# Four-layer transformer with pool, attention and Fourier mixers and routed experts

A Trainium2 kernel in raw Bass, and a series of changes to it. Each change is traced through the code, then its result is given.

The kernel runs four layers over two sequences of 128 tokens. Each layer has a norm, one of three mixers, a second norm, a router and an expert loop. Every engine has its own program, and counting semaphores order the engines; the sync engine streams expert weights into a ring of `RAW` slots, and the scalar and vector engines split them into `w_hi` and `w_lo` in a ring of `RING` slots. The tensor engine gathers tokens, runs the gate, up and down products and combines the results through the eight PSUM banks of `ps`, which the scalar and vector engines empty. The router writes a round count to `rounds`, and the sync, scalar, vector and tensor engines each load it to set their own trip counts, while `base` carries the running number of trips into the semaphore thresholds.

## The inputs

The reference program's inputs, by name, type and shape:

~~~text
x_prompt: float32 [1, 128, 1024]
x_sample: float32 [1, 128, 1024]
cache_k: float32 [1, 1, 128, 16, 64]
cache_v: float32 [1, 1, 128, 16, 64]
c: float32 [1, 1024]
c_ctx: float32 [1024]
ada_w: float32 [4, 1024, 6144]
ada_b: float32 [4, 6144]
norm1_g: float32 [4, 1024]
norm2_g: float32 [4, 1024]
pool_w: float32 [2, 4, 256, 256]
pool_scale: float32 [2, 1024]
attn_wqkv: float32 [1, 1024, 3072]
attn_wo: float32 [1, 1024, 1024]
attn_rpb: float32 [1, 16, 15, 31]
fourier_w: float32 [1, 1024, 1024]
router_w: float32 [1024, 16]
router_b: float32 [16]
moe_w_gate: float32 [4, 16, 1024, 512]
moe_w_up: float32 [4, 16, 1024, 512]
moe_w_down: float32 [4, 16, 512, 1024]
final_norm_g: float32 [1024]
~~~

## The kernel

This version passes the check below. Parts that the changes do not touch are left out, as marked.

~~~python
from contextlib import ExitStack
import numpy as np
import concourse.bass as bass
from concourse import mybir
F32 = mybir.dt.float32
F32R = mybir.dt.float32r
I32 = mybir.dt.int32
ALU = mybir.AluOpType
ACT = mybir.ActivationFunctionType
AX_X = mybir.AxisListType.X
P = 128
D = 1024
DB = D // P
SEQ = 128
NSEQ = 2
T = NSEQ * SEQ
DEPTH = 4
HEADS = 16
HD = 64
PAIRS = HEADS // 2
E = 16
GROUP = 4
NG = E // GROUP
F = 512
FB = F // P
SLOTS = 64
MAX_ROUNDS = T // SLOTS
EPS = 1e-6
SCALE = HD ** -0.5
GRID_W = 64
WIN_ROWS, WIN_COLS = 8, 16
MASKED = -1e30
BLOCKS = [("gu", 0), ("gu", 1), ("dn", 0), ("gu", 2), ("dn", 1), ("gu", 3), ("dn", 2), ("dn", 3)]
UNITS = [(kind, e, i) for kind, e in BLOCKS for i in range(DB if kind == "gu" else FB)]
NU = len(UNITS)
FIRST = {b: UNITS.index((b[0], b[1], 0)) for b in BLOCKS}
END = {b: FIRST[b] + (DB if b[0] == "gu" else FB) - 1 for b in BLOCKS}
RAW = 6
PAIR_LOADS = NU // 2
RING = 4
RAW_CREDIT = 2 * RAW
AFTER_GATE_UP = {END[("gu", e)] + 1: e for e in range(GROUP)}
AFTER_HIDDEN = {END[("gu", 0)] + 3: 0, END[("dn", 0)] + 2: 1, END[("dn", 1)] + 2: 2, END[("dn", 2)] + 2: 3}
AFTER_DOWN = {END[("dn", e)] + 1: e for e in range(GROUP - 1)}
ADA_COLS = 6 * D // (NG * 4)
ADA_NB = ADA_COLS // P
ADA_CHUNKS = 16
NB_MOD = 6 * DB
C_IDENT, C_TRI, C_ONES, C_HALVES, C_IOTA = 0, 128, 256, 384, 448
C_LIMITS, C_BEFORE, C_AFTER, C_END = 576, 579, 595, 611
WM_COLS = 256
WM_RING = 3
# ... lines 53 to 84 left out
def build(nc, x_prompt, x_sample, cache_k, cache_v, c, c_ctx, ada_w, ada_b, norm1_g, norm2_g, pool_w,
# ... lines 86 to 89 left out
    with ctx:
        def sb(name, shape, dt=F32, stack=ctx):
            return stack.enter_context(nc.sbuf_tensor(name, shape, dt))
        def sem(name):
            return ctx.enter_context(nc.semaphore(name))
# ... lines 95 to 106 left out
        pcoef = sb("pcoef", [P, DB, NSEQ])
        ms = sb("ms", [P, T])
        rstd = sb("rstd", [P, T])
        newton = sb("newton", [P, T])
        posx = sb("posx", [P, MAX_ROUNDS * NG, NSEQ, GROUP])
        gx = sb("gx", [P, NG, NSEQ, GROUP])
        rounds = sb("rounds", [P, DEPTH], I32)
        credit = sb("credit", [P, 2])
        ident = const[:, C_IDENT:C_IDENT + P]
        tri = const[:, C_TRI:C_TRI + P]
        ones = const[:, C_ONES:C_ONES + P]
        halves = const[:, C_HALVES:C_HALVES + SLOTS]
        iota = const[:, C_IOTA:C_IOTA + P]
        limits = const[:, C_LIMITS:C_LIMITS + 3]
# ... lines 121 to 192 left out
        ps = ctx.enter_context(nc.psum_tensor("ps", [P, 8, 512], F32))
        B_G, B_U, B_Y, B_T, B_A, B_M = 0, 1, 2, 4, 5, 7
        bias_dram = nc.dram_tensor("bias_rows", [HEADS, 3, P], F32, kind="Internal").ap()
# ... lines 196 to 275 left out
        KINDS = [l % 3 for l in range(DEPTH)]
        N_FIRST_LOADS = 13
        WM_TILES = [("qkv", i) for i in range(12)] + [("wo", i) for i in range(4)] + [("four", i) for i in range(4)]
        WM_AT = {t: n for n, t in enumerate(WM_TILES)}
        KC_AFTER = [32, 80, 96, 128]
        def quarter(t, q):
            return t[:, 2 * q:2 * q + 2, :]
        def per_token(v, q):
            return v[:, 2 * q:2 * q + 2, :].unsqueeze(3).to_broadcast([P, 2, NSEQ, SEQ])
        def by_seq(t):
            return t.rearrange("p d (s t) -> p d s t", s=NSEQ)
        def mod(l, n):
            return mods[:, l, n * DB:(n + 1) * DB, :]
        block = ctx.enter_context(nc.Block())
        @block.sync
        def _(sp):
            def load_ada(layer, chunk, slot):
                sp.dma_start(ada_in[:, slot, :, :],
                             ada_w[layer].rearrange("(b p) n -> p b n", p=P)[:, :, bass.ds(chunk * ADA_COLS, ADA_COLS)]
                             ).then_inc(s_ada_in[slot], 16)
            def load_units(l, e, q):
                kind, _, i = UNITS[2 * q]
                slot = q % RAW
                if kind == "gu":
                    rows = slice(i * P, (i + 2) * P)
                    for n, w in enumerate((moe_w_gate, moe_w_up)):
                        sp.dma_start(raw[:, slot, :, n * F:(n + 1) * F],
                                     w[l, e, rows, :].rearrange("(b p) f -> p b f", p=P)).then_inc(s_raw[slot], 16)
                else:
                    for n in range(2):
                        sp.dma_start(raw[:, slot, n, :],
                                     moe_w_down[l, e, (i + n) * P:(i + n + 1) * P, :]).then_inc(s_raw[slot], 16)
            for chunk in range(ADA_CHUNKS):
                if chunk >= 2:
                    sp.wait_ge(s_ada, chunk - 1)
                load_ada(0, chunk, chunk % 2)
            base = 0
            for l in range(DEPTH):
                def group(k):
                    it = base + k
                    g = k & (NG - 1)
                    def ada_chunk(j):
                        if l == DEPTH - 1:
                            return
                        sp.wait_ge(s_ada, ADA_CHUNKS - 1 + 4 * it + j)
                        sp.sem_inc(s_issue, 1)
                        load_ada(l + 1, g * 4 + j, j % 2)
                    ada_chunk(0)
                    ada_chunk(1)
                    for q in range(PAIR_LOADS):
                        if q == 14:
                            ada_chunk(2)
                        if q == 18:
                            ada_chunk(3)
                        sp.wait_ge(s_lo, it * NU + 2 * q + 2)
                        sp.sem_inc(s_issue, 1)
                        load_units(l, g * GROUP + UNITS[2 * q][1], q)
                with sp.Fori(0, NG) as k:
                    group(k)
                sp.wait_ge(s_rounds, l + 1)
                n = sp.value_load(rounds[0:1, l:l + 1], min_val=1, max_val=MAX_ROUNDS)
                with sp.If(n > 1):
                    with sp.Fori(NG, n * NG) as k:
                        group(k)
                base = sp.snap(base + n * NG)
            sp.wait_ge(s_yts, 4)
            sp.dma_start(y_prompt[0], xio[:, 0, :]).then_inc(s_out, 16)
            sp.dma_start(y_sample[0], xio[:, 1, :]).then_inc(s_out, 16)
            sp.wait_ge(s_out, 32)
        @block.gpsimd
        def _(pool):
            nc.gpsimd.memset(credit[:, 0:1], 0.0).then_inc(s_lo, RAW_CREDIT)
            nc.gpsimd.memset(credit[:, 1:2], 0.0).then_inc(s_unit, RING)
            loads = [
                (const[:, :], k_base),
                (vrow[0:8, 0, :], c_ctx.rearrange("(b p) -> b p", p=P)),
                (vrow[8:16, 0, :], c.rearrange("a (b p) -> (a b) p", p=P)),
                (vrow[16:48, 0, :], norm1_g.rearrange("l (b p) -> (l b) p", p=P)),
                (vrow[48:80, 0, :], norm2_g.rearrange("l (b p) -> (l b) p", p=P)),
                (vrow[80:88, 0, :], final_norm_g.rearrange("(b p) -> b p", p=P)),
# ... lines 356 to 366 left out
            def weight_tile(name, i):
                n = WM_AT[(name, i)]
                if n >= WM_RING:
                    pool.wait_ge(s_wmu, n - WM_RING + 1)
                src = {"qkv": attn_wqkv, "wo": attn_wo, "four": fourier_w}[name][0]
                pool.dma_start(wm[:, n % WM_RING, :, :],
                               src.rearrange("(b p) n -> p b n", p=P)[:, :, i * WM_COLS:(i + 1) * WM_COLS]
                               ).then_inc(s_wm[n % WM_RING], 16)
            for l in range(DEPTH):
                pool.wait_ge(s_xq, 4 * (2 * l) + 4)
                if KINDS[l] == 0:
                    j = l // 3
                    if l == 0:
                        pool.wait_ge(s_vecs, 2)
                    pool.dma_start(kpool[:, :, :], k_pool).then_inc(s_kc, 16)
                    pool.dma_start(wp[:, :, :, :], pool_w[j].rearrange("g (b p) d -> p g b d", p=P)).then_inc(s_kc, 16)
                    nc.gpsimd.memset(zpad[:, :, :, 0:8], 0.0).then_inc(s_pz, 1)
                    nc.gpsimd.memset(zpad[:, :, :, 136:144], 0.0).then_inc(s_pz, 1)
                elif KINDS[l] == 1:
                    for i in range(3):
# ... lines 387 to 407 left out
                    pool.wait_ge(s_kts, 4)
                    pool.dma_start(new_cache_k[0, 0].rearrange("m h d -> m (h d)"), knew[:, :]).then_inc(s_kv, 16)
                    pool.wait_ge(s_qkve, 6)
                    pool.wait_ge(s_qkvo, 6)
                    pool.dma_start(new_cache_v[0, 0].rearrange("m h d -> m (h d)"), vtok[:, 0, :]).then_inc(s_kv, 16)
                    pool.wait_ge(s_kv, 32)
                else:
                    pool.dma_start(kfour[:, :], k_four).then_inc(s_kc, 16)
                    for i in range(4):
                        weight_tile("four", i)
                pool.wait_ge(s_tok, 4 * (l + 1))
                nc.gpsimd.memset(hT[:, :, :], 0.0).then_inc(s_acc0, 1)
        @block.scalar
        def _(ac):
            ac.wait_ge(s_vecs, 1)
            nc.scalar.activation(cact[:, :, :], cond.rearrange("p (s b) -> p s b", s=NSEQ), ACT.Silu).then_inc(s_cact, 1)
            def norm(n):
                for q in range(4):
                    ac.wait_ge(s_xq, 4 * n + q + 1)
                    if n == 0 and q == 0:
                        ac.wait_ge(s_xt, 4)
                    nc.scalar.activation(quarter(work, q), quarter(xT, q), ACT.Square).then_inc(s_sq, 1)
                ac.wait_ge(s_ms, n + 1)
                nc.scalar.activation(rstd[:, :], ms[:, :], ACT.Sqrt).then_inc(s_rt, 1)
            def router(l):
                if KINDS[l] == 1:
                    ac.wait_ge(s_kv, 32)
                ac.wait_ge(s_lg, l + 1)
                nc.scalar.activation(r_sc[:, :, :], ps[:, B_M, 0:2 * E].rearrange("p (s e) -> p s e", s=NSEQ),
                                     ACT.Sigmoid).then_inc(s_sig, 1)
                for b in range(4):
                    ac.wait_ge(s_tok, 4 * l + b + 1)
                    nc.scalar.activation(h_hi[:, b // 2, (b % 2) * 512:(b % 2 + 1) * 512], ps[:, b, :],
                                         ACT.Copy).then_inc(s_thi, 1)
            def mixer_attention():
                for t in range(0, 12, 2):
                    ac.wait_ge(s_wmu, t + 1)
                    bank = ps[:, t % 4, :]
                    if t < 8:
# ... lines 447 to 483 left out
            for l in range(DEPTH):
                norm(2 * l)
                if KINDS[l] == 1:
                    mixer_attention()
                if KINDS[l] == 2:
                    mixer_fourier()
                norm(2 * l + 1)
                router(l)
                ac.wait_ge(s_rounds, l + 1)
                n = ac.value_load(rounds[0:1, l:l + 1], min_val=1, max_val=MAX_ROUNDS)
                with ac.Fori(0, n * NG) as k:
                    it = ac.snap(base + k)
                    it8 = ac.snap(it * 8)
                    it48 = ac.snap(it * NU)
                    def split_hi(u):
                        slot = (u // 2) % RAW
                        if u % 2 == 0:
                            ac.wait_ge(s_raw[slot], it * (32 * PAIR_LOADS // RAW) + 32 * (u // 2 // RAW + 1))
                        ac.wait_ge(s_unit, it48 + (u + 1))
                        nc.scalar.activation(w_hi[:, u % RING, :], raw[:, slot, u % 2, :], ACT.Copy).then_inc(s_hi, 1)
                    def output_hi(e):
                        for b in range(2):
                            if b == 0:
                                ac.wait_ge(s_unit, it48 + (RING + END[("dn", e)] + 1))
                                if e == 0:
                                    ac.wait_ge(s_gcs, it + 1)
                                if e >= 2:
                                    ac.wait_ge(s_comb, it8 + 4)
                            nc.scalar.activation(y_hi[:, e % 2, b * 512:(b + 1) * 512], ps[:, B_Y + b, :], ACT.Copy,
                                                 scale=gcol[:, e:e + 1]).then_inc(s_yhi, 1)
                    for db in range(0, DB, 2):
                        ac.wait_ge(s_ga, it8 + (db + 1))
                        nc.scalar.activation(
                            xg[:, db, :, :].rearrange("p e (h s) -> p h e s", h=2),
                            ps[:, B_A, :].rearrange("p (h e s) -> p h e s", h=2, e=GROUP), ACT.Copy).then_inc(s_gev, 1)
                    for b in range(2):
                        ac.wait_ge(s_oht, it * 2 + (b + 1))
                        nc.scalar.activation(onehotT[:, 2 * b:2 * b + 2, :], ps[:, B_A + b, :].rearrange(
                            "p (e t) -> p e t", e=2), ACT.Copy).then_inc(s_ohs, 1)
                    for u in range(NU):
                        split_hi(u)
                        if u in AFTER_GATE_UP:
                            e = AFTER_GATE_UP[u]
                            ac.wait_ge(s_unit, it48 + (RING + END[("gu", e)] + 1))
                            ac.wait_ge(s_turn, it * GROUP + e)
                            for b in range(2):
                                nc.scalar.activation(gu[:, b * F:(b + 1) * F], ps[:, B_G + b, :], ACT.Copy).then_inc(s_gus, 1)
                        if u in AFTER_HIDDEN:
                            e = AFTER_HIDDEN[u]
                            ac.wait_ge(s_turn, it * GROUP + (e + 1))
                            ac.wait_ge(s_prod, it * GROUP + e)
                            nc.scalar.activation(sg[:, :], ps[:, B_T, 0:FB * SLOTS], ACT.Silu).then_inc(s_silu, 1)
                        if u in AFTER_DOWN:
                            output_hi(AFTER_DOWN[u])
                    output_hi(GROUP - 1)
                base = ac.snap(base + n * NG)
            norm(2 * DEPTH)
# ... lines 541 to 544 left out
        def _(v):
            links = [0]
            def link(ins):
                links[0] += 1
                ins.then_inc(s_link, 1)
                v.wait_ge(s_link, links[0])
            v.wait_ge(s_rows, 1)
            v.tensor_copy(vecs[:, :], ps[:, 4, 0:104]).then_inc(s_vecs, 1)
            v.wait_ge(s_rows, 3)
            v.tensor_copy(adab[:, :], ps[:, 5, 0:192]).then_inc(s_vecs, 1)
            for q in range(4):
                v.wait_ge(s_xt, q + 1)
                v.tensor_copy(quarter(xT, q), ps[:, q, :].rearrange("p (d t) -> p d t", d=2)).then_inc(s_xq, 1)
            v.wait_ge(s_vecs, 2)
            def store_ada(layer, nb, count):
                m = mods[:, layer, :, :].rearrange("p n s -> p (n s)")[:, bass.ds(nb * 2, ADA_NB * 2)]
                bb = adab[:, layer * NB_MOD:(layer + 1) * NB_MOD][:, bass.ds(nb, ADA_NB)]
                v.wait_ge(s_ada, count)
                v.tensor_tensor(m.rearrange("p (n s) -> p n s", s=NSEQ),
                                ps[:, B_M, 0:2 * ADA_NB].rearrange("p (n s) -> p n s", s=NSEQ),
                                bb.unsqueeze(2).to_broadcast([P, ADA_NB, NSEQ]), ALU.add).then_inc(s_adas, 1)
            for chunk in range(ADA_CHUNKS):
                store_ada(0, chunk * ADA_NB, chunk + 1)
            def norm(n, gain, scale, shift):
                v.wait_ge(s_ss, n + 1)
                v.tensor_scalar(ms[:, :], ps[:, B_M, 0:T], 1.0 / D, EPS, ALU.mult, ALU.add).then_inc(s_ms, 1)
                g2 = gain.unsqueeze(2).to_broadcast([P, DB, NSEQ])
                if scale is None:
                    link(v.tensor_copy(amul[:, :, :], g2))
                else:
                    link(v.scalar_tensor_tensor(amul[:, :, :], scale, 1.0, g2, ALU.add, ALU.mult))
                v.wait_ge(s_rt, n + 1)
                link(v.reciprocal(rstd[:, :], rstd[:, :]))
                link(v.tensor_tensor(newton[:, :], rstd[:, :], rstd[:, :], ALU.mult))
                link(v.tensor_tensor(newton[:, :], newton[:, :], ms[:, :], ALU.mult))
                link(v.tensor_scalar(newton[:, :], newton[:, :], -0.5, 1.5, ALU.mult, ALU.add))
                link(v.tensor_tensor(rstd[:, :], rstd[:, :], newton[:, :], ALU.mult))
                r2 = rstd[:, :].unsqueeze(1).to_broadcast([P, 2, T])
                for q in range(4):
                    v.tensor_tensor(quarter(hT, q), quarter(xT, q), r2, ALU.mult).then_inc(s_n1, 1)
                last = s_hq if shift is None else s_n2
                for q in range(4):
                    h = by_seq(quarter(hT, q))
                    v.wait_ge(s_n1, 4 * n + q + 1)
                    v.tensor_tensor(h, h, per_token(amul, q), ALU.mult).then_inc(last, 1)
                if shift is not None:
                    for q in range(4):
                        h = by_seq(quarter(hT, q))
                        v.wait_ge(s_n2, 4 * n + q + 1)
                        v.tensor_tensor(h, h, per_token(shift, q), ALU.add).then_inc(s_hq, 1)
            def residual(src, coef, q):
                for d in range(2):
                    for s in range(NSEQ):
                        x = xT[:, 2 * q + d, s * SEQ:(s + 1) * SEQ]
                        ins = v.scalar_tensor_tensor(x, src(d, s), coef[:, 2 * q + d, s:s + 1], x, ALU.mult, ALU.add)
                ins.then_inc(s_xq, 1)
            def residual_from_banks(done, before, coef, first_bank):
                for q in range(4):
                    v.wait_ge(done, before + q + 1)
                    bank = ps[:, first_bank + q, :]
                    residual(lambda d, s: bank[:, (2 * d + s) * SEQ:(2 * d + s + 1) * SEQ], coef, q)
# ... lines 606 to 630 left out
            def mixer_attention(l):
# ... lines 632 to 646 left out
                def scale_bias_max(hp):
# ... lines 648 to 659 left out
                    link(v.tensor_reduce(mstat[:, par, 0, 1:4:2], soft[:, par, :, P:3 * P], AX_X, ALU.max))
                    v.tensor_scalar(mstat[:, par, 1, :], mstat[:, par, 0, :], -1.0, None, ALU.mult).then_inc(s_max, 1)
                def normalise(hp):
                    par = hp % 2
# ... lines 664 to 679 left out
                copy_output(PAIRS - 1)
                residual_from_banks(s_wmu, WM_AT[("wo", 0)], mod(l, 2), 0)
            def mixer_fourier(l):
                for b in range(1, 8, 2):
                    v.wait_ge(s_f1, b + 1)
                    v.tensor_copy(ftok[:, b // 4, b % 4, :], ps[:, b, :]).then_inc(s_f1o, 1)
                residual_from_banks(s_wmu, WM_AT[("four", 0)], mod(l, 2), 0)
            def router(l):
                v.wait_ge(s_sig, l + 1)
                sc = r_sc[:, :, :]
                link(v.tensor_tensor(r_sel[:, :, :].rearrange("p (s g) e -> p s (g e)", s=NSEQ), sc,
                                     rb[:, :].unsqueeze(1).to_broadcast([P, NSEQ, E]), ALU.add))
                sel = r_sel[:, :, :]
                at = 0
                for i in range(3):
                    m = 3 - i
                    ins = v.tensor_tensor(r_pair[:, :, at:at + m], sel[:, :, i:i + 1].to_broadcast([P, NSEQ * NG, m]),
                                          sel[:, :, i + 1:4], ALU.add)
                    at += m
                link(ins)
                gs = r_gs[:, :, :].rearrange("p s g -> p (s g)")
                link(v.tensor_reduce(gs, r_pair[:, :, :], AX_X, ALU.max))
                def rank(out, val, n):
                    vi = val.unsqueeze(3).to_broadcast([P, n, 4, 4])
                    vj = val.unsqueeze(2).to_broadcast([P, n, 4, 4])
                    ge = r_ge[:, 0:n, :].rearrange("p n (i j) -> p n i j", i=4)
                    gt = r_gt[:, 0:n, :].rearrange("p n (i j) -> p n i j", i=4)
                    v.tensor_tensor(ge, vj, vi, ALU.is_ge)
                    link(v.tensor_tensor(gt, vj, vi, ALU.is_gt))
                    v.tensor_tensor(r_ge[:, 0:n, :], r_ge[:, 0:n, :], before.unsqueeze(1).to_broadcast([P, n, 16]), ALU.mult)
                    link(v.tensor_tensor(r_gt[:, 0:n, :], r_gt[:, 0:n, :], after.unsqueeze(1).to_broadcast([P, n, 16]), ALU.mult))
                    link(v.tensor_tensor(r_ge[:, 0:n, :], r_ge[:, 0:n, :], r_gt[:, 0:n, :], ALU.add))
                    link(v.tensor_reduce(out, ge, AX_X, ALU.add))
                best = r_best[:, :]
                rank(best.rearrange("p (s g) -> p s g", s=NSEQ), r_gs[:, :, :], NSEQ)
                link(v.tensor_scalar(best, best, 0.0, None, ALU.is_equal))
                rank(r_rank[:, :, :], sel, NSEQ * NG)
                link(v.tensor_scalar(r_rank[:, :, :], r_rank[:, :, :], 2.0, None, ALU.is_lt))
                mask = r_mask[:, :, :]
                v.tensor_tensor(mask.rearrange("p s (g e) -> p (s g) e", e=GROUP), r_rank[:, :, :],
                                best.unsqueeze(2).to_broadcast([P, NSEQ * NG, GROUP]), ALU.mult).then_inc(s_mask, 1)
                v.wait_ge(s_mask, l + 1)
                link(v.tensor_tensor(r_w[:, :, :], sc, mask, ALU.mult))
                link(v.tensor_reduce(r_den[:, :], r_w[:, :, :], AX_X, ALU.add))
                link(v.reciprocal(r_den[:, :], r_den[:, :]))
                for s in range(NSEQ):
                    v.tensor_scalar(gx[:, :, s, :], r_w[:, s, :].rearrange("p (g e) -> p g e", g=NG),
                                    r_den[:, s:s + 1], None, ALU.mult)
                for b in range(4):
                    v.wait_ge(s_thi, 4 * l + b + 1)
                    piece = (slice(None), b // 2, slice((b % 2) * 512, (b % 2 + 1) * 512))
                    v.tensor_tensor(h_lo[piece], ps[:, b, :], h_hi[piece].bitcast(F32), ALU.subtract).then_inc(s_tlo, 1)
                v.wait_ge(s_pos, l + 1)
                pm = r_pm[:, :, :, :]
                link(v.scalar_tensor_tensor(pm.rearrange("p s g e -> p s (g e)"),
                                            ps[:, B_M, 0:2 * E].rearrange("p (s e) -> p s e", s=NSEQ),
                                            1.0, mask, ALU.add, ALU.mult))
                for r in range(MAX_ROUNDS):
                    v.tensor_scalar(posx[:, r * NG:(r + 1) * NG, :, :], pm.rearrange("p s g e -> p g s e"),
                                    -1.0 - SLOTS * r, None, ALU.add)
                link(v.tensor_reduce(r_cnt[:, 0:1], ps[:, B_M, 2 * E:3 * E], AX_X, ALU.max))
                link(v.tensor_tensor(r_cnt[:, 1:4], r_cnt[:, 0:1].to_broadcast([P, 3]), limits, ALU.is_gt))
                link(v.tensor_reduce(r_cnt[:, 4:5], r_cnt[:, 1:4], AX_X, ALU.add))
                v.tensor_scalar(rounds[:, l:l + 1], r_cnt[:, 4:5], 1.0, None, ALU.add).then_inc(s_rounds, 1)
                v.wait_ge(s_rounds, l + 1)
            base = 0
            for l in range(DEPTH):
                norm(2 * l, n1g[:, l * DB:(l + 1) * DB], mod(l, 1), mod(l, 0))
                (mixer_pool, mixer_attention, mixer_fourier)[KINDS[l]](l)
                norm(2 * l + 1, n2g[:, l * DB:(l + 1) * DB], mod(l, 4), mod(l, 3))
                router(l)
                n = v.value_load(rounds[0:1, l:l + 1], min_val=1, max_val=MAX_ROUNDS)
                v.wait_ge(s_acc0, l + 1)
                with v.Fori(0, n * NG) as k:
                    it = v.snap(base + k)
                    it8 = v.snap(it * 8)
                    it48 = v.snap(it * NU)
                    g = v.snap(k & (NG - 1))
                    v.wait_ge(s_gc, it)
                    pos = posx[:, :, :, :].rearrange("p k s e -> p (k s e)")[:, bass.ds(k * 8, 8)]
                    v.tensor_tensor(onehot[:, :, :, :].rearrange("p s e c -> p (s e) c"),
                                    iota.unsqueeze(1).to_broadcast([P, 8, P]),
                                    pos.unsqueeze(2).to_broadcast([P, 8, P]), ALU.is_equal).then_inc(s_oh, 1)
                    v.tensor_copy(gsel[:, :, :].rearrange("p s e -> p (s e)"),
                                  gx[:, :, :, :].rearrange("p g s e -> p (g s e)")[:, bass.ds(g * 8, 8)]).then_inc(s_oh, 1)
                    def ada(j):
                        if l < DEPTH - 1:
                            store_ada(l + 1, g * (4 * ADA_NB) + j * ADA_NB, it * 4 + (ADA_CHUNKS + j + 1))
                    def split_lo(u):
                        v.wait_ge(s_hi, it48 + (u + 1))
                        v.tensor_tensor(w_lo[:, u % RING, :], raw[:, (u // 2) % RAW, u % 2, :],
                                        w_hi[:, u % RING, :].bitcast(F32), ALU.subtract).then_inc(s_lo, 1)
                    def output_lo(e):
                        for b in range(2):
                            v.wait_ge(s_yhi, it8 + (2 * e + b + 1))
                            piece = (slice(None), e % 2, slice(b * 512, (b + 1) * 512))
                            v.scalar_tensor_tensor(y_lo[piece], ps[:, B_Y + b, :], gcol[:, e:e + 1],
                                                   y_hi[piece].bitcast(F32), ALU.mult, ALU.subtract).then_inc(s_ylo, 1)
                    def add_up(pair):
                        for q in range(4):
                            v.wait_ge(s_comb, it8 + (4 * pair + q + 1))
                            h = quarter(hT, q)
                            v.tensor_tensor(h, h, ps[:, B_A + q % 2, :].rearrange("p (d t) -> p d t", d=2),
                                            ALU.add).then_inc(s_acc, 1)
                    ada(0)
                    for db in range(1, DB, 2):
                        v.wait_ge(s_ga, it8 + (db + 1))
                        v.tensor_copy(xg[:, db, :, :].rearrange("p e (h s) -> p h e s", h=2),
                                      ps[:, B_A + 1, :].rearrange("p (h e s) -> p h e s", h=2, e=GROUP)).then_inc(s_god, 1)
                    v.wait_ge(s_gc, it + 1)
                    v.tensor_copy(gcol[:, :], ps[:, B_Y, 0:GROUP]).then_inc(s_gcs, 1)
                    for u in range(NU):
                        split_lo(u)
                        if u == END[("gu", 0)] + 1:
                            ada(1)
                        if u in AFTER_HIDDEN:
                            e = AFTER_HIDDEN[u]
                            v.wait_ge(s_silu, it * GROUP + (e + 1))
                            v.tensor_tensor(act[:, :], sg[:, :], ps[:, B_T, FB * SLOTS:2 * FB * SLOTS],
                                            ALU.mult).then_inc(s_prod, 1)
                            v.wait_ge(s_prod, it * GROUP + (e + 1))
                            v.wait_ge(s_unit, it48 + (RING + (END[("dn", e - 1)] + 1 if e else 0)))
                            a3 = act[:, :].rearrange("p (b s) -> p b s", b=FB)
                            v.tensor_copy(a_hl[:, :, 0:SLOTS], a3).then_inc(s_ahi, 1)
                            v.wait_ge(s_ahi, it * GROUP + (e + 1))
                            v.tensor_tensor(a_hl[:, :, SLOTS:2 * SLOTS], a3, a_hl[:, :, 0:SLOTS].bitcast(F32),
                                            ALU.subtract).then_inc(s_alo, 1)
# ... lines 807 to 810 left out
                        if u == NU - 2:
                            ada(2)
                    output_lo(GROUP - 1)
                    ada(3)
                    add_up(1)
                base = v.snap(base + n * NG)
                v.wait_ge(s_acc, base * 8)
                for q in range(4):
                    residual(lambda d, s: hT[:, 2 * q + d, s * SEQ:(s + 1) * SEQ], mod(l, 5), q)
            norm(2 * DEPTH, fing, None, None)
        @block.tensor
        def _(pe):
            pe.wait_ge(s_load, 16 * N_FIRST_LOADS)
            pe.transpose(ps[:, 4, 0:104], vrow[0:104, 0, :], ident[0:104, 0:104]).then_inc(s_rows, 1)
            for i in range(2):
                pe.transpose(ps[:, 5, 96 * i:96 * (i + 1)], vrow[0:96, 1 + i, :], ident[0:96, 0:96]).then_inc(s_rows, 1)
            for q in range(4):
                for d in range(2):
                    for s in range(NSEQ):
                        mm = pe.transpose(ps[:, q, (2 * d + s) * SEQ:(2 * d + s + 1) * SEQ],
                                          xio[:, s, (2 * q + d) * P:(2 * q + d + 1) * P], ident)
                mm.then_inc(s_xt, 1)
# ... lines 833 to 843 left out
            def norm(n):
                for b in range(DB):
                    if b % 2 == 0:
                        pe.wait_ge(s_sq, 4 * n + b // 2 + 1)
                    mm = pe.matmul(ps[:, B_M, 0:T], ones, work[:, b, :], start=(b == 0), stop=(b == DB - 1))
                mm.then_inc(s_ss, 1)
            def router(l):
                n = 2 * l + 1
                for s in range(NSEQ):
                    for b in range(DB):
                        if s == 0 and b % 2 == 0:
                            pe.wait_ge(s_hq, 4 * n + b // 2 + 1)
                        mm = pe.matmul(ps[:, B_M, s * E:(s + 1) * E], hT[:, b, s * SEQ:(s + 1) * SEQ], rw[:, b, :],
                                       start=(b == 0), stop=(b == DB - 1))
                mm.then_inc(s_lg, 1)
                for b in range(4):
                    s, half = b // 2, b % 2
                    for i in range(4):
                        mm = pe.transpose(ps[:, b, i * P:(i + 1) * P], hT[:, 4 * half + i, s * SEQ:(s + 1) * SEQ], ident)
                    mm.then_inc(s_tok, 1)
                pe.wait_ge(s_mask, l + 1)
                pe.matmul(ps[:, B_M, 0:E], tri, r_mask[:, 0, :], start=True, stop=True)
                pe.matmul(ps[:, B_M, E:2 * E], ones, r_mask[:, 0, :], start=True, stop=False)
                pe.matmul(ps[:, B_M, E:2 * E], tri, r_mask[:, 1, :], start=False, stop=True)
                pe.matmul(ps[:, B_M, 2 * E:3 * E], ones, r_mask[:, 0, :], start=True, stop=False)
                pe.matmul(ps[:, B_M, 2 * E:3 * E], ones, r_mask[:, 1, :], start=False, stop=True).then_inc(s_pos, 1)
# ... lines 870 to 878 left out
            def mixer_attention(l):
# ... lines 880 to 928 left out
                def turn(hp):
                    pe.wait_ge(s_prob, hp + 1)
                    if hp >= 1:
                        pe.wait_ge(s_pts, hp)
                    for e in range(2):
                        for i in range(3):
                            mm = pe.transpose(ps[:, 4 + e, i * P:(i + 1) * P], soft[:, hp % 2, e, i * P:(i + 1) * P], ident)
                    mm.then_inc(s_pt2, 1)
# ... lines 937 to 956 left out
                out_project("wo", oT, 0)
            def out_project(name, src, first_bank):
                for i in range(4):
                    n = WM_AT[(name, i)]
                    pe.wait_ge(s_wm[n % WM_RING], 16 * (n // WM_RING + 1))
                    for d in range(2):
                        for b in range(DB):
                            mm = pe.matmul(ps[:, first_bank + i, d * T:(d + 1) * T], wm[:, n % WM_RING, b, d * P:(d + 1) * P],
                                           src[:, b, :], start=(b == 0), stop=(b == DB - 1))
                    mm.then_inc(s_wmu, 1)
            def mixer_fourier(l):
                pe.wait_ge(s_kc, KC_AFTER[l])
# ... lines 969 to 981 left out
                            out = ps[:, g, (2 * d + s) * SEQ:(2 * d + s + 1) * SEQ]
                            pe.matmul(out, ftok[:, s, g, d * P:(d + 1) * P], kfour[:, 0:P], start=True, stop=False)
                            mm = pe.matmul(out, ftok[:, s, g, 256 + d * P:256 + (d + 1) * P], kfour[:, P:2 * P],
                                           start=False, stop=True)
                    mm.then_inc(s_f2, 1)
                pe.wait_ge(s_f2s, 4)
                out_project("four", fT, 0)
            base = 0
            for l in range(DEPTH):
                if l > 0:
                    pe.wait_ge(s_adas, base * 4 + ADA_CHUNKS)
                else:
                    pe.wait_ge(s_adas, ADA_CHUNKS)
                norm(2 * l)
                (mixer_pool, mixer_attention, mixer_fourier)[KINDS[l]](l)
                norm(2 * l + 1)
                pe.wait_ge(s_ms, 2 * l + 2)
                router(l)
                pe.wait_ge(s_rounds, l + 1)
                pe.wait_ge(s_tlo, 4 * l + 4)
                n = pe.value_load(rounds[0:1, l:l + 1], min_val=1, max_val=MAX_ROUNDS)
                with pe.Fori(0, n * NG) as k:
                    it = pe.snap(base + k)
                    it4 = pe.snap(it * 4)
                    it8 = pe.snap(it * 8)
                    it48 = pe.snap(it * NU)
                    def ada(j):
                        if l < DEPTH - 1:
                            ada_chunk(j % 2, it * 32 + 16 * (ADA_CHUNKS // 2 + j // 2 + 1), it4 + (ADA_CHUNKS + j))
                    def gather():
                        pe.wait_ge(s_oh, it * 2 + 2)
                        for db in range(DB):
                            if db < 2:
                                pe.wait_ge(s_acc, it8)
                            elif db % 2 == 0:
                                pe.wait_ge(s_gev, it4 + db // 2)
                            else:
                                pe.wait_ge(s_god, it4 + db // 2)
                            for half, h in enumerate((h_hi, h_lo)):
                                for s in range(NSEQ):
# ... lines 1022 to 1025 left out
                        for e in range(GROUP):
                            if e == 0:
                                pe.wait_ge(s_gev, it4 + 4)
                            if e == 2:
                                pe.wait_ge(s_god, it4 + 4)
                            for s in range(NSEQ):
                                at = (e % 2) * T + s * SEQ
                                mm = pe.transpose(ps[:, B_A + e // 2, at:at + SEQ], onehot[:, s, e, :].bitcast(F32), ident)
                            if e % 2:
                                mm.then_inc(s_oht, 1)
                        pe.wait_ge(s_ylo, it8)
                        for e in range(GROUP):
                            for s in range(NSEQ):
                                mm = pe.matmul(ps[:, B_Y, e:e + 1], onehot[:, s, e, :].bitcast(F32), gsel[:, s, e:e + 1],
                                               start=(s == 0), stop=(s == NSEQ - 1))
                        mm.then_inc(s_gc, 1)
                    def gate_up(e):
                        if e == 0:
                            pe.wait_ge(s_gev, it4 + 4)
                            pe.wait_ge(s_god, it4 + 4)
                        pe.wait_ge(s_gus, it8 + 2 * e)
                        for b in range(DB):
                            u = FIRST[("gu", e)] + b
                            pe.wait_ge(s_lo, it48 + (u + 1 + RAW_CREDIT))
                            for w, first in ((w_hi, True), (w_lo, False)):
                                for n2 in range(2):
                                    mm = pe.matmul(ps[:, B_G + n2, :], xg[:, b, e, :], w[:, u % RING, n2 * F:(n2 + 1) * F],
                                                   start=(b == 0 and first), stop=(b == DB - 1 and not first))
                            mm.then_inc(s_unit, 1)
                    def turn(e):
                        pe.wait_ge(s_gus, it8 + (2 * e + 2))
                        pe.wait_ge(s_prod, it4 + e)
                        for i in range(2 * FB):
                            mm = pe.matmul(ps[:, B_T, i * SLOTS:(i + 1) * SLOTS], gu[:, i * P:(i + 1) * P], halves,
                                           start=True, stop=True)
                        mm.then_inc(s_turn, 1)
                    def down(e):
                        pe.wait_ge(s_alo, it4 + (e + 1))
                        pe.wait_ge(s_ylo, it8 + 2 * e)
                        if e == 0:
                            pe.wait_ge(s_gcs, it + 1)
                        for b in range(FB):
                            u = FIRST[("dn", e)] + b
                            pe.wait_ge(s_lo, it48 + (u + 1 + RAW_CREDIT))
                            for w, first in ((w_hi, True), (w_lo, False)):
                                for n2 in range(2):
                                    mm = pe.matmul(ps[:, B_Y + n2, :], a_hl[:, b, :], w[:, u % RING, n2 * 512:(n2 + 1) * 512],
                                                   start=(b == 0 and first), stop=(b == FB - 1 and not first))
                            mm.then_inc(s_unit, 1)
                    def combine(pair):
                        pe.wait_ge(s_ylo, it8 + (4 * pair + 4))
                        if pair == 0:
                            pe.wait_ge(s_ohs, it * 2 + 2)
                        for q in range(4):
                            c = 4 * pair + q
                            if c >= 2:
                                pe.wait_ge(s_acc, it8 + (c - 1))
                            for d in range(2):
                                n2 = 0
                                for e in range(2):
                                    for y in (y_hi, y_lo):
                                        mm = pe.matmul(ps[:, B_A + q % 2, d * T:(d + 1) * T],
                                                       y[:, e, (2 * q + d) * P:(2 * q + d + 1) * P],
# ... lines 1089 to 1112 left out
            for b in range(4):
                s, half = b // 2, b % 2
                for i in range(4):
                    if s == 0:
                        pe.wait_ge(s_hq, 4 * 2 * DEPTH + (4 * half + i) // 2 + 1)
                    mm = pe.transpose(ps[:, b, i * P:(i + 1) * P], hT[:, 4 * half + i, s * SEQ:(s + 1) * SEQ], ident)
                mm.then_inc(s_yt, 1)
_INS = ["x_prompt", "x_sample", "cache_k", "cache_v", "c", "c_ctx", "ada_w", "ada_b", "norm1_g", "norm2_g", "pool_w",
        "pool_scale", "attn_wqkv", "attn_wo", "attn_rpb", "fourier_w", "router_w", "router_b", "moe_w_gate", "moe_w_up",
        "moe_w_down", "final_norm_g"]
_OUTS = [((1, 128, 1024), "float32"), ((1, 128, 1024), "float32"),
         ((1, 1, 128, 16, 64), "float32"), ((1, 1, 128, 16, 64), "float32")]
def kernel(**inputs):
# ... lines 1126 to 1133 left out
    for name, a in given.items():
        arrays[f"in_{name}_dram"] = a
        args.append(nc.dram_tensor(f"in_{name}_dram", a.shape, _mybir.dt.from_np(a.dtype), kind="ExternalInput").ap())
    for i, (shape, dtype) in enumerate(_OUTS):
        dt = _mybir.dt.from_np(_np.dtype(dtype))
        args.append(nc.dram_tensor(f"out_{i}_dram", shape, dt, kind="ExternalOutput").ap())
# ... lines 1140 to 1143 left out
~~~

## The check

Each version is built for the chip and then run in the instruction-level simulator with its race detector on. The run must end, and the outputs must be finite and agree with the reference within bounds. A version can fail by a data race (a PSUM bank conflict among them), a semaphore race, a deadlock, NaN or inf, wrong values, a read of memory that it has not written, or a refusal by the build. The simulator fills memory that was never written with NaN and refuses most reads of bytes that still belong to an earlier tile.

## Change 1, to the kernel above

~~~diff
--- before.py
+++ after.py
@@ -683,7 +683,7 @@
                 for b in range(1, 8, 2):
                     v.wait_ge(s_f1, b + 1)
                     v.tensor_copy(ftok[:, b // 4, b % 4, :], ps[:, b, :]).then_inc(s_f1o, 1)
-                residual_from_banks(s_wmu, WM_AT[("four", 0)], mod(l, 2), 0)
+                residual_from_banks(s_wmu, WM_AT[("four", 0)], mod(l, 2), 4)
             def router(l):
                 v.wait_ge(s_sig, l + 1)
                 sc = r_sc[:, :, :]
@@ -985,7 +985,7 @@
                                            start=False, stop=True)
                     mm.then_inc(s_f2, 1)
                 pe.wait_ge(s_f2s, 4)
-                out_project("four", fT, 0)
+                out_project("four", fT, 4)
             base = 0
             for l in range(DEPTH):
                 if l > 0:
~~~

The change moves the Fourier output projection from PSUM banks 0 to 3 to banks 4 to 7, in `out_project` and in the `residual_from_banks` call of `mixer_fourier`. Two things are to be checked: whether the `ftok` copies out of banks 4 to 7 finish before `out_project` overwrites those banks, and whether the residual's read of bank 7 finishes before the next `norm` writes `B_M`.

The vector engine copies banks 5 and 7 with `v.tensor_copy(ftok[:, b // 4, b % 4, :], ps[:, b, :])`. The second-stage matmuls take `ftok` as operand and stand before `pe.wait_ge(s_f2s, 4)`, and `out_project` follows in program order. The projection comes behind the consumers of the copies, so this place does not decide.

With first bank 4, quarter 3 of the residual reads bank 7, which is `B_M`. The Fourier layer has l = 2, so the next `norm` has n = 5, and its first matmul into `ps[:, B_M, 0:T]` waits for `s_sq` at 21. The scalar engine raises `s_sq` to 21 once `s_xq` is 21. Twenty of those increments are older, so 21 shows only that quarter 0 is done.

The vector engine may still have quarters 1 to 3 ahead while the tensor engine writes bank 7. The Trainium skill's page "PSUM — Partial Sum Buffer" calls such a pair in one bank and quadrant a collision, and the matmul also overwrites columns that quarter 3 needs. The two accesses race.

Verdict: it fails with a data race.

Result: the version failed with a data race.

~~~text
PsumBankConflict: PSUM bank conflict (core 0): DVE READ(ps) and the earlier PE WRITE(ps) both use PSUM bank 7, partitions 0-31, and nothing orders them: the earlier instruction is PE instruction #4522 and engine DVE is only synchronized with PE instructions through #4521. Two engines may not access one 2048-byte PSUM bank within the same 32-partition quadrant at the same time, reads included and whether or not their bytes overlap (here partitions 0-127 on PE and 0-127 on DVE): the bank is one single-ported RAM per partition and the hardware does not arbitrate. On trn2 the NEFF runs to completion and NRT reports TRAINIUM_NC_ERROR_TYPE_PSUM_COLLISION (NRT_EXEC_COMPLETED_WITH_ERR, code 1004), a colliding read can return corrupted data and a colliding Activation or DVE write is mostly dropped; measured for every pairing of a PE write, an Activation read or write and a DVE read or write in one block, clean across quadrants and across banks. Order the two with a semaphore wait, or put them on different banks. (neuron-cc's scheduler fences such pairs, in a pass concourse does not run; Tile serializes the accesses to each PSUM bank.)
[cut]
~~~

## Change 2, to the kernel above

~~~diff
--- before.py
+++ after.py
@@ -985,7 +985,7 @@
                                            start=False, stop=True)
                     mm.then_inc(s_f2, 1)
                 pe.wait_ge(s_f2s, 4)
-                out_project("four", fT, 0)
+                out_project("four", fT, 4)
             base = 0
             for l in range(DEPTH):
                 if l > 0:
~~~

The change makes the Fourier `out_project` call write PSUM banks 4 to 7, and leaves the vector engine's `residual_from_banks` call at first bank 0. Two things are to be checked: whether the banks that `residual_from_banks` reads hold the finished projection of `fT`, and whether the earlier readers of banks 4 to 7 are done before `out_project` writes them.

The second stage of the transform writes `out = ps[:, g, (2 * d + s) * SEQ:(2 * d + s + 1) * SEQ]`, so the unprojected result lies in banks 0 to 3. The projection now writes `ps[:, first_bank + i, d * T:(d + 1) * T]` in banks 4 to 7 and raises `s_wmu` from 16 to 20. The residual waits for 17 to 20, yet reads banks 0 to 3. Its waits count the projection while its operands are the transform before `fourier_w`, in the same column layout. The product with `fourier_w` never reaches `xT`.

Banks 4 to 7 were read by the `ftok` copies, whose values the second-stage matmuls consume ahead of `out_project`. The next writer of bank 7 is `norm` on the tensor engine itself, and the residual no longer reads there. This place holds, and every word read has been written.

The run therefore ends with finite numbers, but `xT` is wrong from the third layer on. Both `y_prompt` and `y_sample` derive from it. The cache outputs leave in the second layer and stay right.

Verdict: it gives wrong values.

Result: the version gave wrong values.

~~~text
output 0 (1, 128, 1024): relative error 3.419e-01 (under 2e-2 is asked for); farthest at (0, 0, 702): 1.6264541149139404 for -4.992253303527832
output 1 (1, 128, 1024): relative error 3.138e-01 (under 2e-2 is asked for); farthest at (0, 0, 980): 1.2275128364562988 for -3.052990198135376
output 2 (1, 1, 128, 16, 64): relative error 5.962e-07 (under 2e-2 is asked for); farthest at (0, 0, 104, 7, 5): 2.5573596954345703 for 2.557363986968994
output 3 (1, 1, 128, 16, 64): relative error 5.933e-07 (under 2e-2 is asked for); farthest at (0, 0, 79, 10, 39): -1.3891992568969727 for -1.3891953229904175
~~~

## Change 3, to the kernel above

~~~diff
--- before.py
+++ after.py
@@ -38,6 +38,7 @@
 RAW = 6
 PAIR_LOADS = NU // 2
 RING = 4
+GRANT = 1
 RAW_CREDIT = 2 * RAW
 AFTER_GATE_UP = {END[("gu", e)] + 1: e for e in range(GROUP)}
 AFTER_HIDDEN = {END[("gu", 0)] + 3: 0, END[("dn", 0)] + 2: 1, END[("dn", 1)] + 2: 2, END[("dn", 2)] + 2: 3}
@@ -111,7 +112,7 @@
         posx = sb("posx", [P, MAX_ROUNDS * NG, NSEQ, GROUP])
         gx = sb("gx", [P, NG, NSEQ, GROUP])
         rounds = sb("rounds", [P, DEPTH], I32)
-        credit = sb("credit", [P, 2])
+        credit = sb("credit", [P, 8])
         ident = const[:, C_IDENT:C_IDENT + P]
         tri = const[:, C_TRI:C_TRI + P]
         ones = const[:, C_ONES:C_ONES + P]
@@ -346,6 +347,8 @@
         def _(pool):
             nc.gpsimd.memset(credit[:, 0:1], 0.0).then_inc(s_lo, RAW_CREDIT)
             nc.gpsimd.memset(credit[:, 1:2], 0.0).then_inc(s_unit, RING)
+            for n, s in enumerate((s_turn, s_prod, s_gus, s_acc, s_ylo, s_gc)):
+                nc.gpsimd.memset(credit[:, 2 + n:3 + n], 0.0).then_inc(s, GRANT)
             loads = [
                 (const[:, :], k_base),
                 (vrow[0:8, 0, :], c_ctx.rearrange("(b p) -> b p", p=P)),
@@ -525,13 +528,13 @@
                         if u in AFTER_GATE_UP:
                             e = AFTER_GATE_UP[u]
                             ac.wait_ge(s_unit, it48 + (RING + END[("gu", e)] + 1))
-                            ac.wait_ge(s_turn, it * GROUP + e)
+                            ac.wait_ge(s_turn, it * GROUP + e + GRANT)
                             for b in range(2):
                                 nc.scalar.activation(gu[:, b * F:(b + 1) * F], ps[:, B_G + b, :], ACT.Copy).then_inc(s_gus, 1)
                         if u in AFTER_HIDDEN:
                             e = AFTER_HIDDEN[u]
-                            ac.wait_ge(s_turn, it * GROUP + (e + 1))
-                            ac.wait_ge(s_prod, it * GROUP + e)
+                            ac.wait_ge(s_turn, it * GROUP + (e + 1) + GRANT)
+                            ac.wait_ge(s_prod, it * GROUP + e + GRANT)
                             nc.scalar.activation(sg[:, :], ps[:, B_T, 0:FB * SLOTS], ACT.Silu).then_inc(s_silu, 1)
                         if u in AFTER_DOWN:
                             output_hi(AFTER_DOWN[u])
@@ -755,7 +758,7 @@
                     it8 = v.snap(it * 8)
                     it48 = v.snap(it * NU)
                     g = v.snap(k & (NG - 1))
-                    v.wait_ge(s_gc, it)
+                    v.wait_ge(s_gc, it + GRANT)
                     pos = posx[:, :, :, :].rearrange("p k s e -> p (k s e)")[:, bass.ds(k * 8, 8)]
                     v.tensor_tensor(onehot[:, :, :, :].rearrange("p s e c -> p (s e) c"),
                                     iota.unsqueeze(1).to_broadcast([P, 8, P]),
@@ -786,7 +789,7 @@
                         v.wait_ge(s_ga, it8 + (db + 1))
                         v.tensor_copy(xg[:, db, :, :].rearrange("p e (h s) -> p h e s", h=2),
                                       ps[:, B_A + 1, :].rearrange("p (h e s) -> p h e s", h=2, e=GROUP)).then_inc(s_god, 1)
-                    v.wait_ge(s_gc, it + 1)
+                    v.wait_ge(s_gc, it + 1 + GRANT)
                     v.tensor_copy(gcol[:, :], ps[:, B_Y, 0:GROUP]).then_inc(s_gcs, 1)
                     for u in range(NU):
                         split_lo(u)
@@ -797,7 +800,7 @@
                             v.wait_ge(s_silu, it * GROUP + (e + 1))
                             v.tensor_tensor(act[:, :], sg[:, :], ps[:, B_T, FB * SLOTS:2 * FB * SLOTS],
                                             ALU.mult).then_inc(s_prod, 1)
-                            v.wait_ge(s_prod, it * GROUP + (e + 1))
+                            v.wait_ge(s_prod, it * GROUP + (e + 1) + GRANT)
                             v.wait_ge(s_unit, it48 + (RING + (END[("dn", e - 1)] + 1 if e else 0)))
                             a3 = act[:, :].rearrange("p (b s) -> p b s", b=FB)
                             v.tensor_copy(a_hl[:, :, 0:SLOTS], a3).then_inc(s_ahi, 1)
@@ -814,7 +817,7 @@
                     ada(3)
                     add_up(1)
                 base = v.snap(base + n * NG)
-                v.wait_ge(s_acc, base * 8)
+                v.wait_ge(s_acc, base * 8 + GRANT)
                 for q in range(4):
                     residual(lambda d, s: hT[:, 2 * q + d, s * SEQ:(s + 1) * SEQ], mod(l, 5), q)
             norm(2 * DEPTH, fing, None, None)
@@ -1012,7 +1015,7 @@
                         pe.wait_ge(s_oh, it * 2 + 2)
                         for db in range(DB):
                             if db < 2:
-                                pe.wait_ge(s_acc, it8)
+                                pe.wait_ge(s_acc, it8 + GRANT)
                             elif db % 2 == 0:
                                 pe.wait_ge(s_gev, it4 + db // 2)
                             else:
@@ -1033,7 +1036,7 @@
                                 mm = pe.transpose(ps[:, B_A + e // 2, at:at + SEQ], onehot[:, s, e, :].bitcast(F32), ident)
                             if e % 2:
                                 mm.then_inc(s_oht, 1)
-                        pe.wait_ge(s_ylo, it8)
+                        pe.wait_ge(s_ylo, it8 + GRANT)
                         for e in range(GROUP):
                             for s in range(NSEQ):
                                 mm = pe.matmul(ps[:, B_Y, e:e + 1], onehot[:, s, e, :].bitcast(F32), gsel[:, s, e:e + 1],
@@ -1043,7 +1046,7 @@
                         if e == 0:
                             pe.wait_ge(s_gev, it4 + 4)
                             pe.wait_ge(s_god, it4 + 4)
-                        pe.wait_ge(s_gus, it8 + 2 * e)
+                        pe.wait_ge(s_gus, it8 + 2 * e + GRANT)
                         for b in range(DB):
                             u = FIRST[("gu", e)] + b
                             pe.wait_ge(s_lo, it48 + (u + 1 + RAW_CREDIT))
@@ -1053,15 +1056,15 @@
                                                    start=(b == 0 and first), stop=(b == DB - 1 and not first))
                             mm.then_inc(s_unit, 1)
                     def turn(e):
-                        pe.wait_ge(s_gus, it8 + (2 * e + 2))
-                        pe.wait_ge(s_prod, it4 + e)
+                        pe.wait_ge(s_gus, it8 + (2 * e + 2) + GRANT)
+                        pe.wait_ge(s_prod, it4 + e + GRANT)
                         for i in range(2 * FB):
                             mm = pe.matmul(ps[:, B_T, i * SLOTS:(i + 1) * SLOTS], gu[:, i * P:(i + 1) * P], halves,
                                            start=True, stop=True)
                         mm.then_inc(s_turn, 1)
                     def down(e):
                         pe.wait_ge(s_alo, it4 + (e + 1))
-                        pe.wait_ge(s_ylo, it8 + 2 * e)
+                        pe.wait_ge(s_ylo, it8 + 2 * e + GRANT)
                         if e == 0:
                             pe.wait_ge(s_gcs, it + 1)
                         for b in range(FB):
~~~

The change gives six more semaphores an initial count of `GRANT` through memsets of a wider `credit`, and adds `GRANT` to many of the waits on them. Two things are to be checked: whether each wait raised by `GRANT` still stands for the same finished work, and whether the waits on `s_ylo` and `s_acc` in `combine` imply complete `y_lo` pieces and emptied `B_A` banks.

Each new memset adds `GRANT`, which is 1, to one of six semaphores. A threshold raised by 1 is met after the same engine increments: `turn(0)` asks `s_gus` for 3, the memset plus both `gu` copies. The raised waits stand for the same work.

`combine` keeps two old thresholds. Step c = 4 * pair + q writes bank `B_A + q % 2`, so c = 2 reuses bank 5 from c = 0 and has to follow step 0 of `add_up`. Its wait `pe.wait_ge(s_acc, it8 + (c - 1))` asks for 1 in the first trip, and the memset alone supplies 1. The tensor engine goes from c = 1 straight into bank 5, while the vector engine, released by `s_comb` at 1, is adding bank 5 to quarter 0 of `hT`. That read and that write are unordered.

The `s_ylo` wait is short by one as well: pair 1 asks for 8 and passes with seven pieces, before the second half of expert 3's `y_lo`. Pair 0 comes before pair 1 in the trip, so the race on bank 5 is met before that one.

Verdict: it fails with a data race.

Result: the version failed with a data race.

~~~text
PsumBankConflict: PSUM bank conflict (core 0): DVE READ(ps) and the earlier PE WRITE(ps) both use PSUM bank 5, partitions 0-31, and nothing orders them: the earlier instruction is PE instruction #776 and engine DVE is only synchronized with PE instructions through #760. Two engines may not access one 2048-byte PSUM bank within the same 32-partition quadrant at the same time, reads included and whether or not their bytes overlap (here partitions 0-127 on PE and 0-127 on DVE): the bank is one single-ported RAM per partition and the hardware does not arbitrate. On trn2 the NEFF runs to completion and NRT reports TRAINIUM_NC_ERROR_TYPE_PSUM_COLLISION (NRT_EXEC_COMPLETED_WITH_ERR, code 1004), a colliding read can return corrupted data and a colliding Activation or DVE write is mostly dropped; measured for every pairing of a PE write, an Activation read or write and a DVE read or write in one block, clean across quadrants and across banks. Order the two with a semaphore wait, or put them on different banks. (neuron-cc's scheduler fences such pairs, in a pass concourse does not run; Tile serializes the accesses to each PSUM bank.)
[cut]
~~~
